# A change to a kernel

A Trainium2 kernel in raw Bass. Each change is traced through the code before it is run; then its result is given, and at the end why.

## The inputs

From the reference program:

~~~python
D_MODEL = 1024
BATCH = 1
SEQ = 512
DEPTH = 1
FOX_HEADS = 4
FOX_HEAD_DIM = D_MODEL // 16
RET_HEADS = 4
RET_HEAD_DIM = D_MODEL // 16
GDN_HEADS = 4
GDN_HEAD_DIM = D_MODEL // 8
FOX_WIDTH = FOX_HEADS * FOX_HEAD_DIM
RET_WIDTH = RET_HEADS * RET_HEAD_DIM
GDN_WIDTH = GDN_HEADS * GDN_HEAD_DIM
D_MIX = FOX_WIDTH + RET_WIDTH + GDN_WIDTH
Q_BLOCK = 128
RET_CHUNK = 128
GDN_CHUNK = 64
CONV_WIDTH = 4
RET_ANGLE_BASE = 10000.0
N_GROUPS = 4
EXPERTS_PER_GROUP = 8
TOP_K_EXPERTS = 2
EXPERT_FF = D_MODEL // 4
NORM_EPS = 1e-6
IN_SPLITS = (FOX_WIDTH, FOX_WIDTH, FOX_WIDTH, FOX_HEADS,
             RET_WIDTH, RET_WIDTH, RET_WIDTH, RET_WIDTH,
             GDN_WIDTH, GDN_WIDTH, GDN_WIDTH, GDN_WIDTH, GDN_HEADS, GDN_HEADS)
D_IN = sum(IN_SPLITS)
kernel_name = "hybrid_fox_retnet_gdn_hmoe"
F32 = jnp.float32
~~~

The reference program's inputs, by name, type and shape:

~~~text
x: float32 [1, 512, 1024]
norm1_w: float32 [1, 1024]
w_in: float32 [1, 1024, 3852]
fox_forget_bias: float32 [1, 4]
gdn_conv_w: float32 [1, 4, 1536]
gdn_a_log: float32 [1, 4]
gdn_dt_bias: float32 [1, 4]
gdn_norm_w: float32 [1, 128]
w_out: float32 [1, 1024, 1024]
norm2_w: float32 [1, 1024]
router_group_w: float32 [1, 1024, 4]
router_group_b: float32 [1, 4]
router_expert_w: float32 [1, 1024, 32]
router_expert_b: float32 [1, 4, 8]
expert_w1: float32 [1, 4, 8, 1024, 256]
expert_w3: float32 [1, 4, 8, 1024, 256]
expert_w2: float32 [1, 4, 8, 256, 1024]
final_norm_w: float32 [1024]
~~~

## The kernel

This version passes the check below. Parts that the changes do not touch are left out, as marked.

~~~python
from contextlib import ExitStack
import math
import numpy as np
import concourse.bass as bass
from concourse import mybir
F32 = mybir.dt.float32
F32R = mybir.dt.float32r
BF16 = mybir.dt.bfloat16
I32 = mybir.dt.int32
U32 = mybir.dt.uint32
ACT = mybir.ActivationFunctionType
ALU = mybir.AluOpType
AX_X = mybir.AxisListType.X
P = 128
D = 1024
S = 512
T = S // P
KC = D // P
HK = KC // 2
NH = 4
HD = 64
GW = NH * P
EPS = 1e-6
NG = 4
EG = 8
NE = NG * EG
FF = 256
CAP = 64
PAIRS = NE // 2
NEG = -1e30
LEVELS = 6
HB = P // 2
FQ, FK, FV, FFG = 0, 256, 512, 768
RQ, RK, RV, RG = 772, 1028, 1284, 1540
GQ, GK, GV, GZ, GA, GB = 1796, 2308, 2820, 3332, 3844, 3848
WMAX = 260
GROUPS = [("n", "zb", GZ + 260, 260), ("n", "fv", FV, 260),
# ... lines 38 to 41 left out
GIDX = {g[1]: i for i, g in enumerate(GROUPS)}
NIN = len(GROUPS)
GR_IN = 2 * NIN
OUTB = [(0, 512), (512, 256), (768, 256)]
NOUT = len(OUTB)
QUARTERS = [(0, 1), (4, 5), (6, 7), (2, 3)]
GRANULES = [(i // 2, i % 2, 2, tuple(range(i % 2 * HK, i % 2 * HK + HK)), GROUPS[i // 2][2], GROUPS[i // 2][3], GROUPS[i // 2][0])
# ... lines 49 to 51 left out
GR = len(GRANULES)
PART_DONE, _at = {}, 0
for _g, (_n, _i, _parts, _, _, _, _kind) in enumerate(GRANULES):
    _at += _i < _parts - 1
    PART_DONE[_g] = _at if _i < _parts - 1 else ("y", _n, (T if _kind == "n" else 2) - 1)
AFTER = {g: [] for g in range(GR_IN)}
# ... lines 58 to 77 left out
FOX = [(u // T, u % T) for u in range(NH // 2 * T)]
NFOX = len(FOX)
KSTEPS = NFOX + 2
WS = {1: 1, 3: 2, 5: 3}
OO = {0: 0, 2: 1, 4: 2, 6: 3}
RS = {0: (0, 0), 1: (0, 2), 3: (2, 0), 4: (2, 2)}
RO = {2: (0, 1), 5: (2,), 6: (3,)}
MT = [4, 5, 6, 7, 2, 3]
PW = [S - j * P for j in range(T)]
POFF = [sum(PW[:j]) for j in range(T)]
# ... lines 88 to 139 left out
ORDER_A, ORDER_B = tensor_orders()
BANK = {}
# ... lines 142 to 152 left out
CONST = {}
# ... lines 154 to 159 left out
NCONST = _at
NSTAY = CONST["tri"][0]
def constant_table():
    c = np.zeros((P, NCONST), np.float32)
    def put(name, v):
        a, n = CONST[name]
        c[:, a:a + n] = np.asarray(v, np.float32).reshape(P, n)
    r = np.arange(P)
    row, col = r[:, None], r[None, :]
# ... lines 169 to 194 left out
    put("iota", np.tile(np.arange(CAP).reshape(4, 16).T.ravel(), (P, 1)))
    put("tok1", pos + 1)
    put("thr", np.tile(np.arange(8) * CAP, (P, 1)))
    put("desc", np.tile(NE - np.arange(NE), (P, 1)))
    put("gdesc", np.tile(NG - np.arange(NG), (P, 1)))
# ... lines 200 to 202 left out
def build(nc, consts, x, n1w, w_in, foxb, convw, alog, dtb, gnw, w_out, n2w, rgw, rgb, rew, reb,
          ew1, ew3, ew2, fnw, out):
    KB = 1024
    BASE = 16512
# ... lines 207 to 209 left out
    RM = R2 + 29 * KB
# ... lines 211 to 215 left out
    R3 = R4 + 20 * KB
    with ExitStack() as ctx:
        def at(name, shape, offset, dt=F32):
            return nc.alloc_sbuf_tensor_at(name, shape, dt, offset=BASE + offset)
        def sem(name):
            return ctx.enter_context(nc.semaphore(name))
        arena = ctx.enter_context(nc.sbuf_tensor("arena", [P, (229344 - BASE) // 4 - 16], F32))
        CT = at("CT", [P, NCONST], C0)
        def const(name, *dims):
            a, n = CONST[name]
            v = CT[:, a:a + n]
            return v if not dims else v.rearrange(dims[0], **dims[1])
        tri, ident, strict = const("tri"), const("ident"), const("strict")
# ... lines 229 to 237 left out
        PDT = at("PDT", [P, 4], q0 + 32)
        PAL = at("PAL", [P, 4], q0 + 64)
        PFB = at("PFB", [P, 4], q0 + 96)
        PRB = at("PRB", [P, NG + NE], q0 + 128)
        PCW = at("PCW", [P, 4, 12], q0 + 288)
        PGN = at("PGN", [P, P], q0 + 480)
# ... lines 244 to 273 left out
        FX = [R9 + (8 + 2 * i) * KB for i in range(6)] + [R1 + (20 + 2 * i) * KB for i in range(6)]
        Sx = [[at(f"Sx{i}{j}", [P, S], FX[j + 2 * i]) for j in range(2)] for i in range(2)]
        Pf = [[at(f"Pf{i}{j}", [P, S], FX[6 + j + 2 * i]) for j in range(2)] for i in range(2)]
        PT = [[at(f"PT{i}{j}", [P, T, P], FX[(4 if i == 0 else 10) + j]) for j in range(2)] for i in range(2)]
        small = at("small", [P, 1024], R9 + 16 * KB)
        attnT = at("attnT", [P, T, NH, P], R5)
        def pair(name, slot):
            return [at(f"{name}{i}", [P, NH, P], R4 + (slot * 2 + i) * 2 * KB) for i in range(2)]
        Nm, Xm, Um, Ym, Dm = (pair(n, i) for i, n in enumerate(("Nm", "Xm", "Um", "Ym", "Dm")))
# ... lines 283 to 285 left out
        def compact(a, n):
            return a.rearrange("p h n -> p (h n)")[:, n * NH * HB:(n + 1) * NH * HB].rearrange("p (h n) -> p h n", h=NH)
        Xc, Uc, Yc = [compact(a, 0) for a in Xm], [compact(a, 1) for a in Xm], [compact(a, 0) for a in Ym]
        UP, DN = slice(0, HB), slice(HB, P)
# ... lines 290 to 306 left out
        def sml(a, n):
            return small[:, a:a + n]
        GAB = sml(0, 32).rearrange("p (t n) -> p t n", t=T)
        FFT = sml(32, 16).rearrange("p (t n) -> p t n", t=T)
# ... lines 311 to 318 left out
        pb = [ctx.enter_context(nc.psum_tensor(f"bank{i}", [P, 512], F32)) for i in range(8)]
# ... lines 320 to 341 left out
        def psum(name):
            return pb[BANK[name][0]]
        def part(a, g):
            n, w = len(GRANULES[g][3]), GRANULES[g][5]
            if n == HK:
                return a[:, :, 0:w]
            return a.rearrange("p c n -> p (c n)")[:, 0:n * w].rearrange("p (c n) -> p c n", c=n)
        def out_chunks(n):
            c0, w = OUTB[n]
            return range(c0 // P, (c0 + w) // P)
        def vb4(name, r=slice(0, P)):
            return psum(name)[r, 0:NH * HB].rearrange("p (h n) -> p h n", h=NH)
        def wait_full(e, name):
            b, n = BANK[name]
            e.wait_ge(full[b], n + 1)
        def wait_read(e, name):
            b, n = BANK[name]
            e.wait_ge(free[b], n + 1)
        def release(ins, name):
            return ins.then_inc(free[BANK[name][0]], 1)
        tcol = {"v0": 8, "v1": 10, "k0": 4, "k1": 6, "q0": 0, "q1": 2}
        CONVN = {"v0": 0, "v1": 2, "k0": 4, "k1": 6, "q0": 8, "q1": 10}
        x2 = at("x2", [P, T, D], R3)
# ... lines 365 to 369 left out
        rtA = at("rtA", [P, 1024], R3 + 32 * KB)
        rtB = at("rtB", [P, 1024], R3 + 36 * KB)
# ... lines 372 to 381 left out
        oy = [at(f"oy{i}", [P, D], oy0 + 4 * i * KB) for i in range(3)]
        assert oy0 + 12 * KB <= q0
        sa = at("sa", [P, FF], R3 + 28 * KB)
        hid = at("hid", [P, 2, P], R3 + 29 * KB)
        hidT = at("hidT", [P, 2, P], R3 + 30 * KB)
        sel = at("sel", [P, T, 2, CAP], R3 + 36 * KB)
        ix0 = R3 + 41 * KB + 192
        emp = at("emp", [P, 1], ix0)
        dst_i = [at(f"dst{i}", [P, 1], ix0 + 32 * (i + 1), I32) for i in range(3)]
        tok_i = [at(f"tok{i}", [P, 1], ix0 + 32 * (i + 4), I32) for i in range(3)]
        dsts = at("dsts", [P, PAIRS], ix0 + 224, I32)
        assert ix0 + 224 + 16 * PAIRS <= 229344 - BASE
        TG = at("TG", [P, T, PAIRS, 4], R3 + 38 * KB)
        slot = at("slot", [P, PAIRS, 3], ix0 + 224 + 4 * PAIRS)
# ... lines 396 to 402 left out
        rv4 = lambda a, n, w: (rtA if n == 0 else rtB)[:, a:a + T * w].rearrange("p (t n) -> p t n", t=T)
        Wt, rank, oh1, oh2, LG = rv4(0, 0, NE), rv4(128, 0, NE), rv4(256, 0, NE), rv4(384, 0, NE), rv4(512, 0, NG + NE)
        r1 = lambda i: rtA[:, 656 + 4 * i:660 + 4 * i]
        gm, gmx, gsum, gp, m1, m2, mm1, e2, den, gate0, gate1, ss2, r2, ssf, rf = (r1(i) for i in range(15))
        ssp = rtA[:, 740:756]
        Mc = rtA[:, 760:760 + (T + 1) * NE]
        cmax = rtA[:, 720:721]
        npf = rtA[:, 721:722]
        npi = at("npi", [P, 1], R3 + 32 * KB + 4 * 736, I32)
        ml, t32, M32, ge = rv4(0, 1, NE), rv4(128, 1, NE), rv4(256, 1, NE), rv4(384, 1, NG)
        us = rv4(956, 0, PAIRS)
        goh, gd, pen, t8 = rv4(400, 1, NG), rv4(940, 0, NG), rv4(432, 1, NG), rtB[:, 448:456]
        cbd = nc.dram_tensor("cbd", [2, NH * T, P], F32, kind="Internal")
        h2d = nc.dram_tensor("h2d", [S, D], F32, kind="Internal")
        yd = nc.dram_tensor("yd", [2 * S, D], F32, kind="Internal")
        w1v = ew1.rearrange("(a q) p n -> q p a n", a=2)
        w3v = ew3.rearrange("(a q) p n -> q p a n", a=2)
        w2v = ew2[0].rearrange("(a g) e (p c) d -> (g e) p a (c d)", a=2, c=2)
# ... lines 421 to 428 left out
        w2_full = [sem(f"w2_full{i}") for i in range(3)]
        sel_ready = sem("sel_ready"); idx_full = sem("idx_full"); idx_ready = sem("idx_ready"); gathered = [sem(f"gathered{i}") for i in range(3)]
        xt_full = sem("xt_full"); xt_ready = sem("xt_ready"); up_full = sem("up_full"); gate_full = sem("gate_full"); sa_ready = sem("sa_ready"); loop_self = sem("loop_self"); next_rank = sem("next_rank"); pool_step = sem("pool_step")
        hid_ready = sem("hid_ready"); ht_full = sem("ht_full"); ht_ready = sem("ht_ready")
        oyA = sem("oyA"); oyB = sem("oyB"); scattered = [sem(f"scattered{i}") for i in range(3)]; s_fn = sem("s_fn")
        s_y = [sem(f"s_y{t}") for t in range(T)]
        s_zero = sem("s_zero"); zero_set = sem("zero_set"); gw_ready = sem("gw_ready"); gw_full = sem("gw_full")
        selt_full = sem("selt_full"); last_full = sem("last_full"); yy_done = sem("yy_done")
        LAST = [(0, 1), (2, 3), (4, 7), (5, 6)]
        acc_done = sem("acc_done")
        ssf_done = sem("ssf_done"); fin_done = sem("fin_done")
        def third(p, u):
            return p * (6 if u % 3 == 0 else 5) + u // 3
        def passes(e, unit, start, stop=None):
            start(0)
            e.wait_ge(route_done, 1)
            n = e.value_load(npi[0:1, 0:1], min_val=1, max_val=S // CAP)
            with e.Fori(0, n) as p:
                for u in range(PAIRS):
                    unit(p, u)
                if stop is not None:
                    stop(p)
                e.sem_inc(pass_done, 1)
                with e.If(p + 1 < n):
                    start(p + 1)
            return n
        def col(a, q):
            return a[:, bass.ds(q, 1)] if not isinstance(q, int) else a[:, q:q + 1]
        block = ctx.enter_context(nc.Block())
        @block.sync
        def _(sp):
# ... lines 460 to 465 left out
            def granule(g):
                if g >= 3:
                    sp.wait_ge(wlo_done, g - 2)
                _, _, _, chunks, c0, w, _ = GRANULES[g]
                src = w_in[0] if g < GR_IN else w_out[0]
                sp.dma_start(part(raw[g % 3], g),
                             src[chunks[0] * P:(chunks[-1] + 1) * P, c0:c0 + w].rearrange("(c p) n -> p c n", p=P)
                             ).then_inc(raw_full[g % 3], 16)
# ... lines 474 to 483 left out
            def columns_out():
                sp.wait_ge(cum_done, 2)
                sp.dma_start(cbd.ap()[0].rearrange("n p -> p n"), c8,
                             allow_slow_non_contiguous=True).then_inc(s_bw, 16)
                sp.dma_start(cbd.ap()[1].rearrange("n p -> p n"), cum[:, 0:16],
                             allow_slow_non_contiguous=True).then_inc(s_bw, 16)
            def keys_in():
                sp.dma_start(cB8[:, :, :].rearrange("p h n -> p (h n)"), cbd.ap()[0:1].rearrange("o n p -> o (n p)").broadcast_to([P, NH * S])
                             ).then_inc(s_cB, 16)
            def rows_in(t):
                sp.dma_start(gB[t], cbd.ap()[1:2, NH * t:NH * (t + 1), :].rearrange("o (a b) n -> o a b n", a=2).broadcast_to([P, 2, 2, P])
                             ).then_inc(s_gB[t], 16)
            sp.wait_ge(zero_set, 1)
            for g in range(3, GR_IN + 4):
                granule(g)
# ... lines 499 to 508 left out
                if 4 <= g < 12:
                    sp.dma_start(yd.ap().rearrange("(a p) d -> a p d", p=P)[g - 4], zt[:, :]).then_inc(s_zero, 16)
            sp.wait_ge(mixg_done, NH)
            for t in range(T):
                sp.dma_start(x2[:, t, :], x[0, t * P:(t + 1) * P, :]).then_inc(s_x2, 16)
            sp.dma_start(n2p[:, :], n2w[0].rearrange("(c p) -> p c", p=P),
                         allow_slow_non_contiguous=True).then_inc(s_rw, 16)
            sp.dma_start(rw[:, :, 0:NG], rgw[0].rearrange("(c p) g -> p c g", p=P)).then_inc(s_rw, 16)
            sp.dma_start(rw[:, :, NG:], rew[0].rearrange("(c p) g -> p c g", p=P)).then_inc(s_rw, 16)
            def load_w1(u):
                sp.dma_start(w1[u % 4][:, :, :], w1v[u]).then_inc(w1_full[u % 4], 16)
            def load_w3(u):
                sp.dma_start(w3[u % 3][:, :, :], w3v[u]).then_inc(w3_full[u % 3], 16)
            def load_w2(u):
                sp.dma_start(w2[u % 3][:, :, :], w2v[u]).then_inc(w2_full[u % 3], 16)
# ... lines 524 to 534 left out
            for n in range(NOUT):
# ... lines 536 to 540 left out
                cs = slice(OUTB[n][0], sum(OUTB[n]))
                sp.dma_start(h2d.ap().rearrange("(t p) d -> p t d", p=P)[:, :, cs], x2[:, :, cs]).then_inc(s_h2d, 16)
            sp.wait_ge(slots_freed, 3)
            load_w1(2)
            load_w3(2)
            load_w2(2)
            sp.wait_ge(s_h2d, 16 * NOUT)
            sp.wait_ge(ssp_done, 1)
            wait_read(sp, ("hT", KC - 2))
            wait_read(sp, ("hT", KC - 1))
            load_w1(3)
            sp.wait_ge(route_done, 1)
            n = sp.value_load(npi[0:1, 0:1], min_val=1, max_val=S // CAP)
            with sp.Fori(0, n) as p:
                for u in range(PAIRS - 3):
                    U = p * PAIRS + u
                    if u == 0:
# ... lines 558 to 584 left out
        def _(pe):
            order = {0: list(ORDER_A), 1: list(ORDER_B)}
            def begin(name):
                b, n = BANK[name]
                assert order[b // 4].pop(0) == name, name
                if n:
                    pe.wait_ge(free[b], n)
                return pb[b]
            def end(ins, name):
                ins.then_inc(full[BANK[name][0]], 1)
# ... lines 595 to 626 left out
            def four(name, f):
                ps = begin(name)
                for h in range(NH):
                    o = ps[:, h * P:(h + 1) * P]
                    m = f(h, o)
                end(m, name)
            def blocks(name, f, parts=(UP, DN)):
                ps = begin(name)
                for h in range(NH):
                    for r in parts:
                        m = f(h, r, ps[r, h * HB:(h + 1) * HB])
                end(m, name)
            def mm(o, l, r):
                return pe.matmul(o, l, r, start=True, stop=True)
# ... lines 641 to 791 left out
            def attention_tile(b):
                wait_read(pe, ("fO", T + b))
            def turn_mixed(q):
                for c in QUARTERS[q]:
                    if c == 2:
                        pe.wait_ge(mixr_done, 1)
                    elif c >= 4:
                        pe.wait_ge(mixg_done, c - 3)
                    four(("mT", c), lambda t, o: pe.transpose(o, mix[:, t, c * P:(c + 1) * P], ident))
# ... lines 801 to 807 left out
            def turn_x2(n, i):
                c = out_chunks(n)[i]
                for t in range(T):
                    wait_read(pe, ("y", NIN + n, t))
                four(("hT", c), lambda t, o: pe.transpose(o, x2[:, t, c * P:(c + 1) * P], ident))
            def logits(n, i):
                c = out_chunks(n)[i]
                ps = begin(("lg",)) if c == 0 else psum(("lg",))
                if c == 0:
                    pe.wait_ge(rw_ready, 1)
                wait_read(pe, ("hT", c))
                for t in range(T):
                    m = pe.matmul(ps[:, t * (NG + NE):(t + 1) * (NG + NE)], x2T[:, c, t * P:(t + 1) * P],
                                  rw[:, c, :], start=(c == 0 and t == 0), stop=(c == KC - 1),
                                  skip_group_check=True)
                if c == KC - 1:
                    end(m, ("lg",))
# ... lines 825 to 827 left out
                granule(GR_IN + 2 * n + 3, between=lambda b: logits(n - 1, b) if b < some else None)
            some = len(out_chunks(NOUT - 1))
            for i in range(some):
                turn_x2(NOUT - 1, i)
            for i in range(some):
                logits(NOUT - 1, i)
            pe.wait_ge(m_done, 1)
            name = ("rank",)
            ps = begin(name)
            for t in range(T):
                w = (T - 1 - t) * NE
                pe.matmul(ps[:, t * NE:(t + 1) * NE], rankb[:, :], Mb[:, t * NE:(t + 1) * NE], start=(t == 0), stop=False,
                          skip_group_check=True)
                if t < T - 1:
                    pe.matmul(ps[:, (t + 1) * NE:T * NE], onesb[:, :],
                              Mb[:, t * NE:(t + 1) * NE].unsqueeze(1).broadcast_to([P, T - 1 - t, NE]),
                              start=False, stop=False, skip_group_check=True)
            for t in range(T):
                m = pe.matmul(ps[:, T * NE:(T + 1) * NE], onesb[:, :], Mb[:, t * NE:(t + 1) * NE], start=False,
                              stop=(t == T - 1), skip_group_check=True)
            end(m, name)
            def indices(U, q):
                pe.wait_ge(sel_ready, U + 1)
                pe.wait_ge(idx_ready, U + 1)
                for t in range(T):
                    w = 4 if q or not isinstance(U, int) else 2
                    m = pe.matmul(pb[0][:, 0:w], sel[:, t, :, :], TG[:, t, q:q + 1, 0:w], start=(t == 0), stop=(t == T - 1))
                m.then_inc(idx_full, 1)
                if w == 2:
                    pe.wait_ge(gw_ready, 1)
                    for t in range(T):
                        m = pe.matmul(pb[0][:, 2:4], sel[:, t, :, :], TG[:, t, q:q + 1, 2:4], start=(t == 0), stop=(t == T - 1),
                                      skip_group_check=True)
                    m.then_inc(gw_full, 1)
            def turn(U, s, use):
                pe.wait_ge(gathered[s], use * 16 + 16)
                pe.wait_ge(xt_ready, 2 * U + 2)
                for c in range(KC):
                    m = pe.transpose(pb[1 + c // 4][:, (c % 4) * P:(c % 4 + 1) * P], xg[s][:, c * P:(c + 1) * P], ident)
                m.then_inc(xt_full, 1)
            def start(p):
                indices(p * PAIRS, 0)
                indices(p * PAIRS + 1, 1)
                turn(p * PAIRS, 0, p * 6)
            def unit(p, u):
                U, s = p * PAIRS + u, u % 3
                pe.wait_ge(xt_ready, 2 * U + 4)
                pe.wait_ge(w1_full[u % 4], (p * 4 + u // 4) * 16 + 16)
                pe.wait_ge(sa_ready, U + 1)
                for c in range(KC):
                    for e in range(2):
                        r = slice(e * CAP, (e + 1) * CAP)
                        m = pe.matmul(pb[3][r, 0:FF], xT[:, c, r], w1[u % 4][:, e, c * FF:(c + 1) * FF],
                                      start=(c == 0), stop=(c == KC - 1), skip_group_check=True)
                m.then_inc(gate_full, 1)
                if u == 0:
                    indices(U + 2, 2)
                if u == PAIRS - 1:
                    pe.wait_ge(idx_ready, U + 2)
                    for t in range(T):
                        m = pe.transpose(pb[0][:, t * P:(t + 1) * P], sel[:, t, :, :].rearrange("p a n -> p (a n)"), ident)
                    m.then_inc(selt_full, 1)
                pe.wait_ge(w3_full[s], third(p, u) * 16 + 16)
                pe.wait_ge(hid_ready, U + 1)
                for c in range(KC):
                    for e in range(2):
                        r = slice(e * CAP, (e + 1) * CAP)
                        m = pe.matmul(pb[7][r, 0:FF], xT[:, c, r], w3[s][:, e, c * FF:(c + 1) * FF],
                                      start=(c == 0), stop=(c == KC - 1), skip_group_check=True)
                m.then_inc(up_full, 1)
                if u + 1 < PAIRS:
                    turn(U + 1, (u + 1) % 3, third(p, u + 1))
                pe.wait_ge(hid_ready, U + 2)
                pe.wait_ge(ht_ready, U + 1)
                for c in range(2):
                    m = pe.transpose(pb[4][:, c * P:(c + 1) * P], hid[:, c, :], ident)
                m.then_inc(ht_full, 1)
                if u + 3 < PAIRS:
                    indices(U + 3, u + 3)
                pe.wait_ge(ht_ready, U + 2)
                pe.wait_ge(w2_full[s], third(p, u) * 16 + 16)
                pe.wait_ge(oyA, U + 1)
                pe.wait_ge(oyB, U + 1)
                for n in range(2):
                    for c in range(2):
                        for e in range(2):
                            r = slice(e * CAP, (e + 1) * CAP)
                            m = pe.matmul(pb[5 + n][r, :], hidT[:, c, r],
                                          w2[s][:, e, c * D + n * 512:c * D + (n + 1) * 512],
                                          start=(c == 0), stop=(c == 1), skip_group_check=True)
                m.then_inc(slots_freed, 1)
# ... lines 919 to 925 left out
        def weight_high(e, g):
            e.wait_ge(raw_full[g % 3], 16 * (g // 3 + 1))
            if g >= 2:
                used = PART_DONE[g - 2]
                if isinstance(used, int):
                    e.wait_ge(half_used, used)
                else:
                    wait_full(e, used)
            e.activation(part(whi[g % 2], g), part(raw[g % 3], g), ACT.Copy).then_inc(whi_done, 1)
        @block.scalar
        def _(act):
            cnt = [0]
            def link(ins):
                cnt[0] += 1
                ins.then_inc(act_self, 1)
                act.wait_ge(act_self, cnt[0])
# ... lines 942 to 1016 left out
            def task(k):
# ... lines 1018 to 1029 left out
                elif k[0] == "ssT" and k[1] == 1:
                    act.wait_ge(ss_read, 2)
                    act.activation(rks, ssk, ACT.Sqrt, bias=eps)
                    act.activation(rqs[:, :], ssq, ACT.Sqrt, scale=float(P), bias=const("eps128")).then_inc(root_done, 1)
                elif k[0] == "decx":
                    for t in (k[1], k[1] + 1):
# ... lines 1036 to 1128 left out
            def squares_and_columns(n):
                for t in range(T):
                    wait_read(act, ("y", NIN + n, t))
                    for j in range(OUTB[n][0] // 256, sum(OUTB[n]) // 256):
                        link(act.activation(sqj[:, :], x2[:, t, j * 256:(j + 1) * 256], ACT.Square,
                                            accum_out=ssp[:, 4 * t + j:4 * t + j + 1]))
                if n == NOUT - 1:
                    act.sem_inc(ssp_done, 1)
                for c in list(out_chunks(n))[:1 if n == NOUT - 1 else None]:
                    name = ("hT", c)
                    wait_full(act, name)
                    release(act.activation(x2T[:, c, :], psum(name)[:, :], ACT.Copy), name)
# ... lines 1141 to 1149 left out
            act.wait_ge(rexp_in, 1)
            act.activation(gd, gd, ACT.Exp).then_inc(rexp_done, 1)
            act.wait_ge(rexp_in, 2)
            act.activation(e2, mm1, ACT.Exp).then_inc(rexp_done, 1)
            act.activation(PDT[0:1, 0:1], eps[0:1, :], ACT.Silu)
            def turned(U):
                act.wait_ge(xt_full, U + 2)
                act.wait_ge(up_full, U + 1)
                for c in range(HK):
                    m = act.activation(xT[:, c, :], pb[1][:, c * P:(c + 1) * P], ACT.Copy, scale=n2p[:, c:c + 1])
                m.then_inc(xt_ready, 1)
            def unit(p, u):
                U, s = p * PAIRS + u, u % 3
                act.wait_ge(gate_full, U + 2)
                act.activation(sa[:, :], pb[3][:, 0:FF], ACT.Silu, scale=slot[:, u, 0:1]).then_inc(sa_ready, 1)
                if u == PAIRS - 1:
                    act.wait_ge(selt_full, p + 1)
                    act.activation(selT[:, :], pb[0][:, :], ACT.Copy)
                act.wait_ge(ht_full, U + 2)
                act.activation(hidT[:, :, :], pb[4][:, 0:2 * P].rearrange("p (c n) -> p c n", n=P), ACT.Copy).then_inc(ht_ready, 1)
                if u + 1 < PAIRS:
                    turned(U + 1)
# ... lines 1172 to 1179 left out
        def _(pool):
            cnt = [0]
            def link(ins):
                cnt[0] += 1
                ins.then_inc(pool_self, 1)
                pool.wait_ge(pool_self, cnt[0])
            def weight_low(g):
                pool.wait_ge(whi_done, g + 1)
                pool.tensor_tensor(part(wlo[g % 2], g), part(raw[g % 3], g), part(whi[g % 2], g).bitcast(F32),
                                   ALU.subtract).then_inc(wlo_done, 1)
            def bc(m):
                return m.unsqueeze(1).broadcast_to([P, NH, P])
# ... lines 1192 to 1211 left out
            def masked(t):
                i = t % 2
                pool.wait_ge(d_exp, t + 1)
                pool.tensor_tensor(Ym[i][:, :, :], Dm[i][:, :, :], bc(strict), ALU.mult).then_inc(ds_ready, 1)
                pool.tensor_tensor(Dm[i][:, :, :], Dm[i][:, :, :], bc(tri), ALU.mult).then_inc(di_ready, 1)
# ... lines 1217 to 1254 left out
            for k in range(3):
                pool.dma_start(oy[k][:, 0:KC], fnw.rearrange("(p c) -> p c", c=KC)).then_inc(scattered[k], 16)
            pool.wait_ge(s_h2d, 16 * NOUT)
            def gather(U, s):
                pool.wait_ge(idx_ready, U + 2)
                pool.sem_inc(pool_step, 1)
                pool.indirect_dma_start(xg[s][:, :], None, h2d.ap()[:, :],
                                        bass.IndirectOffsetOnAxis(ap=tok_i[s][:, 0:1].bitcast(U32), axis=0),
                                        bounds_check=S - 1, oob_is_err=False).then_inc(gathered[s], 16)
            def scatter(U, s):
                pool.wait_ge(oyA, U + 2)
                pool.wait_ge(oyB, U + 2)
                pool.sem_inc(pool_step, 1)
                pool.indirect_dma_start(yd.ap()[:, :],
                                        bass.IndirectOffsetOnAxis(ap=dst_i[s][:, 0:1].bitcast(U32), axis=0),
                                        oy[s][:, :], None, bounds_check=2 * S - 1, oob_is_err=False).then_inc(scattered[s], 16)
            def unit(p, u):
                U, s = p * PAIRS + u, u % 3
                if u < PAIRS - 1:
                    scatter(U, s)
                if u + 3 < PAIRS:
                    gather(U + 3, s)
            def start(p):
                if not isinstance(p, int):
                    scatter(p * PAIRS - 1, 0)
                for k in range(3):
                    gather(p * PAIRS + k, k)
# ... lines 1282 to 1286 left out
        def _(dve):
            cnt = [0]
            def link(ins):
                cnt[0] += 1
                ins.then_inc(dve_self, 1)
                dve.wait_ge(dve_self, cnt[0])
            def v4(name):
                return psum(name)[:, :].rearrange("p (h n) -> p h n", h=NH)
            dve.memset(rs[0:1, 0:1], 1.0).then_inc(one_set, 1)
            dve.memset(zt[:, :], 0.0).then_inc(zero_set, 1)
            for i in range(2):
                dve.memset(Um[i][DN, :, UP], 0.0)
# ... lines 1299 to 1472 left out
            for k in range(KSTEPS):
                if k < NFOX:
                    pr, t = FOX[k]
                    w = (t + 1) * P
                    for i in range(2):
# ... lines 1478 to 1489 left out
                        dve.wait_ge(free[BANK[name][0]], BANK[name][1] + 1)
                        dve.tensor_scalar(nmx[:, u:u + 1], mx[:, u:u + 1], -float(HD ** -0.5), None, ALU.mult).then_inc(sx_ready, 1)
                if k in WS:
                    n = WS[k]
# ... lines 1494 to 1545 left out
            def gate_step(h):
                for t in range(T):
                    m = mix[:, t, GW + h * P:GW + (h + 1) * P]
                    j = dve.scalar_tensor_tensor(out=m, in0=kbg[:, t, h, :], scalar=rn[:, 4 * t + h:4 * t + h + 1],
                                                 in1=m, op0=ALU.mult, op1=ALU.mult)
                j.then_inc(mixg_done, 1)
            def retention_step():
                for t in range(T):
                    for h in range(NH):
                        m = mix[:, t, 256 + h * HD:256 + (h + 1) * HD]
                        j = dve.scalar_tensor_tensor(out=m, in0=oret[:, t, h * HD:(h + 1) * HD],
                                                     scalar=ssx4[:, 4 * t + h:4 * t + h + 1],
                                                     in1=m, op0=ALU.mult, op1=ALU.mult)
                j.then_inc(mixr_done, 1)
            def low_part(c):
                name = ("mT", c)
                dve.wait_ge(hhi_done, 2 * T + MT.index(c) + 1)
                release(dve.tensor_tensor(hLo[:, c, :], psum(name)[:, :], hHi[:, c, :].bitcast(F32), ALU.subtract), name)
# ... lines 1564 to 1595 left out
            dve.wait_ge(ss2_done, 1)
            dve.reciprocal(r2, ss2).then_inc(r2_done, 1)
            name = ("lg",)
            wait_full(dve, name)
# ... lines 1600 to 1604 left out
            def top(src, desc, mx_, one, scratch, n):
                b = lambda a: a.unsqueeze(2).broadcast_to([P, T, n])
                link(dve.tensor_reduce(mx_, src, AX_X, ALU.max))
                link(dve.tensor_tensor(scratch, src, b(mx_), ALU.is_equal))
                link(dve.tensor_tensor(scratch, scratch, desc.unsqueeze(1).broadcast_to([P, T, n]), ALU.mult))
                link(dve.tensor_reduce(gmx, scratch, AX_X, ALU.max))
                link(dve.tensor_tensor(one, scratch, b(gmx), ALU.is_equal))
            gl, el = LG[:, :, 0:NG], LG[:, :, NG:]
            top(gl, const("gdesc"), gm, goh, ge, NG)
            dve.tensor_tensor(gd, gl, gm.unsqueeze(2).broadcast_to([P, T, NG]), ALU.subtract).then_inc(rexp_in, 1)
            link(dve.tensor_scalar(pen, goh, -1.0, -NEG, ALU.add, ALU.mult))
            link(dve.tensor_tensor(ml.rearrange("p t (g e) -> p t g e", g=NG), el.rearrange("p t (g e) -> p t g e", g=NG),
                                   pen.unsqueeze(3).broadcast_to([P, T, NG, EG]), ALU.add))
            top(ml, const("desc"), m1, oh1, t32, NE)
            link(dve.scalar_tensor_tensor(out=ml, in0=oh1, scalar=3 * NEG, in1=ml, op0=ALU.mult, op1=ALU.add))
            top(ml, const("desc"), m2, oh2, t32, NE)
            link(dve.tensor_tensor(M32, oh1, oh2, ALU.add))
            dve.tensor_copy(Mb[:, :].rearrange("p (t n) -> p t n", t=T), M32).then_inc(m_done, 1)
            dve.tensor_tensor(mm1, m2, m1, ALU.subtract).then_inc(rexp_in, 1)
            link(dve.tensor_scalar(t32, M32, -8.0 * S, 8.0 * S, ALU.mult, ALU.add))
            dve.tensor_copy(TG[:, :, :, 1], r2.unsqueeze(2).broadcast_to([P, T, PAIRS]))
            b1 = const("tok1").unsqueeze(2).broadcast_to([P, T, NE])
            link(dve.scalar_tensor_tensor(out=Wt, in0=oh2, scalar=float(S), in1=b1, op0=ALU.mult, op1=ALU.add))
            link(dve.tensor_tensor(Wt, Wt, M32, ALU.mult))
            w4 = Wt.rearrange("p t (a u) -> p t a u", a=2)
            link(dve.tensor_tensor(TG[:, :, :, 0], w4[:, :, 0, :], w4[:, :, 1, :], ALU.add))
            name = ("rank",)
            wait_full(dve, name)
            link(dve.tensor_tensor(rank, psum(name)[:, 0:T * NE].rearrange("p (t n) -> p t n", t=T), t32, ALU.add))
            def passes_needed():
                link(dve.tensor_reduce(cmax, psum(("rank",))[:, T * NE:(T + 1) * NE], AX_X, ALU.max))
                link(dve.tensor_scalar(t8, const("thr"), cmax, None, ALU.is_lt))
                link(dve.tensor_reduce(npf, t8, AX_X, ALU.add))
                dve.tensor_copy(npi[:, :], npf).then_inc(route_done, 1)
            def choice_weights():
                dve.wait_ge(rexp_done, 1)
                link(dve.tensor_reduce(gsum, gd, AX_X, ALU.add))
                link(dve.reciprocal(gp, gsum))
                dve.wait_ge(rexp_done, 2)
                link(dve.tensor_scalar(den, e2, 1.0, None, ALU.add))
                link(dve.reciprocal(den, den))
                link(dve.tensor_tensor(gate0, gp, den, ALU.mult))
                link(dve.tensor_tensor(gate1, gate0, e2, ALU.mult))
            def gate_columns():
                h1, h2 = (a.rearrange("p t (a u) -> p t a u", a=2) for a in (oh1, oh2))
                g0, g1 = (g.unsqueeze(2).broadcast_to([P, T, PAIRS]) for g in (gate0, gate1))
                link(dve.tensor_tensor(TG[:, :, :, 3], h1[:, :, 0, :], h1[:, :, 1, :], ALU.add))
                link(dve.tensor_tensor(us, h2[:, :, 0, :], h2[:, :, 1, :], ALU.add))
                link(dve.tensor_tensor(us, us, g1, ALU.mult))
                link(dve.tensor_tensor(TG[:, :, :, 2], TG[:, :, :, 3], g0, ALU.mult))
                link(dve.tensor_tensor(us, us, TG[:, :, :, 2], ALU.add))
                dve.tensor_tensor(TG[:, :, :, 2], us, TG[:, :, :, 1], ALU.mult).then_inc(gw_ready, 1)
            def one_hots(U, q):
                dve.wait_ge(idx_full, U + 1)
                r4 = rank.rearrange("p t (a u) -> p t a u", a=2)
                ev = r4[:, :, :, q:q + 1]
                it = const("iota").unsqueeze(1).broadcast_to([P, 2 * T, CAP]).rearrange("p (t e) n -> p t e n", t=T)
                dve.tensor_tensor(sel[:, :, :, :], it, ev.broadcast_to([P, T, 2, CAP]), ALU.is_equal).then_inc(sel_ready, 1)
            def entries(U, q, s, turned):
                dve.wait_ge(idx_full, U + 2)
                link2(dve.tensor_scalar(emp[:, :], pb[0][:, 0:1], 0.0, 4.0 * 2 * S, ALU.is_equal, ALU.mult), U * 2 + 1)
                w = 3 if q or not isinstance(U, int) else 1
                dve.tensor_copy(slot[:, q, 0:w], pb[0][:, 1:1 + w])
                link2(dve.scalar_tensor_tensor(out=col(dsts, q), in0=pb[0][:, 0:1], scalar=-1.0, in1=emp[:, :],
                                               op0=ALU.add, op1=ALU.add), U * 2 + 2)
                dve.wait_ge(xt_full, turned + 1)
                dve.tensor_scalar(tok_i[s][:, :], col(dsts, q), (S - 1) | (4 * S), None, ALU.bitwise_and).then_inc(idx_ready, 1)
            def turned(U):
                dve.wait_ge(xt_full, U + 2)
                dve.wait_ge(up_full, U + 1)
                dve.tensor_tensor(xT[:, 4:8, :], pb[2][:, :].rearrange("p (c n) -> p c n", n=P),
                                  n2p[:, 4:8].unsqueeze(2).broadcast_to([P, HK, P]), ALU.mult).then_inc(xt_ready, 1)
            def link2(ins, n):
                ins.then_inc(loop_self, 1)
                dve.wait_ge(loop_self, n)
            def unit(p, u):
                U, s = p * PAIRS + u, u % 3
                dve.wait_ge(sa_ready, U + 2)
                dve.wait_ge(up_full, U + 2)
                dve.wait_ge(ht_full, U + 1)
                v = lambda a: a.rearrange("q (p c) -> q p c", c=2)
                dve.scalar_tensor_tensor(out=hid[:, :, :].rearrange("q c p -> q p c"), in0=v(pb[7][:, 0:FF]),
                                         scalar=slot[:, u, 1:2], in1=v(sa[:, :]), op0=ALU.mult,
                                         op1=ALU.mult).then_inc(hid_ready, 1)
                if u + 1 < PAIRS:
                    turned(U + 1)
                if u + 3 < PAIRS:
                    entries(U + 3, u + 3, s, U + 1)
                if u + 4 < PAIRS:
                    one_hots(U + 4, u + 4)
                dve.wait_ge(slots_freed, U + 4)
                dve.wait_ge(scattered[s], third(p, u) * 16 + 16)
                dve.tensor_copy(dst_i[s][:, :], dsts[:, u:u + 1])
                for i, done in enumerate((oyA, oyB)):
                    cs = slice(i * 512, (i + 1) * 512)
                    dve.scalar_tensor_tensor(out=oy[s][:, cs], in0=xg[s][:, cs], scalar=slot[:, u, 2:3], in1=pb[5 + i][:, :],
                                             op0=ALU.mult, op1=ALU.add).then_inc(done, 1)
            def stop(p):
                dve.tensor_scalar(rank, rank, -float(CAP), None, ALU.add).then_inc(next_rank, 1)
                dve.wait_ge(next_rank, p + 1)
            def start(p):
                for k in range(3):
                    one_hots(p * PAIRS + k, k)
                    if isinstance(p, int) and k == 0:
                        choice_weights()
                    entries(p * PAIRS + k, k, k, p * PAIRS)
                    if isinstance(p, int) and k == 0:
                        gate_columns()
                        dve.wait_ge(gw_full, 1)
                        dve.tensor_copy(slot[:, 0, 1:3], pb[0][:, 2:4])
                        passes_needed()
                    if k == 1:
                        turned(p * PAIRS)
                one_hots(p * PAIRS + 3, 3)
            passes(dve, unit, start, stop)
            dve.wait_ge(s_fn, 16)
            def finish(t):
                dve.wait_ge(ssf_done, 2 * t + 2)
                dve.reciprocal(rf[:, t:t + 1], ssf[:, t:t + 1]).then_inc(rf_done, 1)
                dve.wait_ge(rf_done, t + 1)
                dve.scalar_tensor_tensor(out=yt[t][:, 1, :], in0=yt[t][:, 0, :], scalar=rf[:, t:t + 1], in1=fnb[:, :],
                                         op0=ALU.mult, op1=ALU.mult).then_inc(fin_done, 1)
# ... lines 1727 to 1740 left out
_INS = ["x", "norm1_w", "w_in", "fox_forget_bias", "gdn_conv_w", "gdn_a_log", "gdn_dt_bias", "gdn_norm_w", "w_out",
        "norm2_w", "router_group_w", "router_group_b", "router_expert_w", "router_expert_b",
        "expert_w1", "expert_w3", "expert_w2", "final_norm_w"]
_OUTS = [((1, S, D), "float32")]
def kernel(**inputs):
# ... lines 1746 to 1752 left out
    args = [nc.dram_tensor("const_dram", table.shape, _mybir.dt.from_np(table.dtype), kind="ExternalInput").ap()]
    for name in _INS:
# ... lines 1755 to 1759 left out
        args.append(nc.dram_tensor(f"in_{name}_dram", a.shape, _mybir.dt.from_np(a.dtype), kind="ExternalInput").ap())
    for i, (shape, dtype) in enumerate(_OUTS):
        dt = _mybir.dt.from_np(_np.dtype(dtype))
        args.append(nc.dram_tensor(f"out_{i}_dram", shape, dt, kind="ExternalOutput").ap())
# ... lines 1764 to 1767 left out
~~~

## The check

Each version is built for the chip and then run in the instruction-level simulator with its race detector on. The run must end, and the outputs must be finite and agree with the reference within bounds. A version can fail by a data race, a semaphore race, a deadlock, NaN or inf, wrong values, a read of memory that it has not written, or a refusal by the build. The simulator fills memory that was never written with NaN and refuses most reads of bytes that still belong to an earlier tile. The race detector takes semaphore waits and drains, with what follows from them, as order. Queue order serves between TensorE's matmuls and transposes, except in the row-tile case below; on another engine it does not order a compute instruction's write after an earlier compute instruction's read, whatever the distance. It also counts as data races, when nothing orders them, two engines on one PSUM bank and 32-partition quadrant, reads included; two matmuls from different row tiles of one tiling mode into one bank and quadrant; and two Pool instructions in which different Q7 cores both read or both write the same 16 partitions, the cores being counted from each operand's start partition. A wait on an engine's compute instruction covers its earlier compute instructions. Most reads of SBUF or PSUM bytes last written under another tensor's name are refused, padding included.

## Change 1, to the kernel above

~~~diff
--- before.py
+++ after.py
@@ -385,6 +385,7 @@
         hid = at("hid", [P, 2, P], R3 + 29 * KB)
         hidT = at("hidT", [P, 2, P], R3 + 30 * KB)
         sel = at("sel", [P, T, 2, CAP], R3 + 36 * KB)
+        sel1 = at("sel1", [P, T, 2, CAP], R3 + 29 * KB)
         ix0 = R3 + 41 * KB + 192
         emp = at("emp", [P, 1], ix0)
         dst_i = [at(f"dst{i}", [P, 1], ix0 + 32 * (i + 1), I32) for i in range(3)]
@@ -409,9 +410,9 @@
         cmax = rtA[:, 720:721]
         npf = rtA[:, 721:722]
         npi = at("npi", [P, 1], R3 + 32 * KB + 4 * 736, I32)
-        ml, t32, M32, ge = rv4(0, 1, NE), rv4(128, 1, NE), rv4(256, 1, NE), rv4(384, 1, NG)
+        ml, t32, M32, ge = rv4(0, 1, NE), rv4(128, 1, NE), rv4(512, 0, NE), rv4(384, 1, NG)
         us = rv4(956, 0, PAIRS)
-        goh, gd, pen, t8 = rv4(400, 1, NG), rv4(940, 0, NG), rv4(432, 1, NG), rtB[:, 448:456]
+        goh, gd, pen, t8 = rv4(400, 1, NG), rv4(940, 0, NG), rv4(432, 1, NG), rtA[:, 724:732]
         cbd = nc.dram_tensor("cbd", [2, NH * T, P], F32, kind="Internal")
         h2d = nc.dram_tensor("h2d", [S, D], F32, kind="Internal")
         yd = nc.dram_tensor("yd", [2 * S, D], F32, kind="Internal")
@@ -432,7 +433,7 @@
         hid_ready = sem("hid_ready"); ht_full = sem("ht_full"); ht_ready = sem("ht_ready")
         oyA = sem("oyA"); oyB = sem("oyB"); scattered = [sem(f"scattered{i}") for i in range(3)]; s_fn = sem("s_fn")
         s_y = [sem(f"s_y{t}") for t in range(T)]
-        s_zero = sem("s_zero"); zero_set = sem("zero_set"); gw_ready = sem("gw_ready"); gw_full = sem("gw_full")
+        s_zero = sem("s_zero"); zero_set = sem("zero_set"); gw_ready = sem("gw_ready")
         selt_full = sem("selt_full"); last_full = sem("last_full"); yy_done = sem("yy_done")
         LAST = [(0, 1), (2, 3), (4, 7), (5, 6)]
         acc_done = sem("acc_done")
@@ -548,6 +549,7 @@
             sp.wait_ge(ssp_done, 1)
             wait_read(sp, ("hT", KC - 2))
             wait_read(sp, ("hT", KC - 1))
+            sp.wait_ge(xt_full, 2)
             load_w1(3)
             sp.wait_ge(route_done, 1)
             n = sp.value_load(npi[0:1, 0:1], min_val=1, max_val=S // CAP)
@@ -831,6 +833,11 @@
                 turn_x2(NOUT - 1, i)
             for i in range(some):
                 logits(NOUT - 1, i)
+            idb = ident.bitcast(BF16)
+            def keep_running(n):
+                for _ in range(n):
+                    pe.matmul(pb[3][:, 0:256], idb[:, 0:P], idb[:, 0:256], start=True, stop=True)
+            keep_running(56)
             pe.wait_ge(m_done, 1)
             name = ("rank",)
             ps = begin(name)
@@ -846,19 +853,23 @@
                 m = pe.matmul(ps[:, T * NE:(T + 1) * NE], onesb[:, :], Mb[:, t * NE:(t + 1) * NE], start=False,
                               stop=(t == T - 1), skip_group_check=True)
             end(m, name)
-            def indices(U, q):
+            keep_running(8)
+            def first_rows():
+                pe.wait_ge(sel_ready, 1)
+                pe.wait_ge(xt_ready, 2)
+                for c in range(KC):
+                    for t in range(T):
+                        m = pe.matmul(pb[1 + c // 4][:, (c % 4) * P:(c % 4 + 1) * P], x2[:, t, c * P:(c + 1) * P],
+                                      sel[:, t, :, :], start=(t == 0), stop=(t == T - 1), skip_group_check=True)
+                m.then_inc(xt_full, 1)
+            def indices(U, q, rows=sel, at=0):
                 pe.wait_ge(sel_ready, U + 1)
-                pe.wait_ge(idx_ready, U + 1)
+                if at == 0:
+                    pe.wait_ge(idx_ready, U + 1)
                 for t in range(T):
-                    w = 4 if q or not isinstance(U, int) else 2
-                    m = pe.matmul(pb[0][:, 0:w], sel[:, t, :, :], TG[:, t, q:q + 1, 0:w], start=(t == 0), stop=(t == T - 1))
+                    m = pe.matmul(pb[0][:, at:at + 4], rows[:, t, :, :], TG[:, t, q:q + 1, 0:4], start=(t == 0), stop=(t == T - 1),
+                                  skip_group_check=True)
                 m.then_inc(idx_full, 1)
-                if w == 2:
-                    pe.wait_ge(gw_ready, 1)
-                    for t in range(T):
-                        m = pe.matmul(pb[0][:, 2:4], sel[:, t, :, :], TG[:, t, q:q + 1, 2:4], start=(t == 0), stop=(t == T - 1),
-                                      skip_group_check=True)
-                    m.then_inc(gw_full, 1)
             def turn(U, s, use):
                 pe.wait_ge(gathered[s], use * 16 + 16)
                 pe.wait_ge(xt_ready, 2 * U + 2)
@@ -866,9 +877,15 @@
                     m = pe.transpose(pb[1 + c // 4][:, (c % 4) * P:(c % 4 + 1) * P], xg[s][:, c * P:(c + 1) * P], ident)
                 m.then_inc(xt_full, 1)
             def start(p):
-                indices(p * PAIRS, 0)
-                indices(p * PAIRS + 1, 1)
-                turn(p * PAIRS, 0, p * 6)
+                if isinstance(p, int):
+                    first_rows()
+                    pe.wait_ge(gw_ready, 1)
+                    indices(0, 0)
+                    indices(1, 1, sel1, 4)
+                else:
+                    indices(p * PAIRS, 0)
+                    indices(p * PAIRS + 1, 1)
+                    turn(p * PAIRS, 0, p * 6)
             def unit(p, u):
                 U, s = p * PAIRS + u, u % 3
                 pe.wait_ge(xt_ready, 2 * U + 4)
@@ -1622,15 +1639,16 @@
             dve.tensor_copy(Mb[:, :].rearrange("p (t n) -> p t n", t=T), M32).then_inc(m_done, 1)
             dve.tensor_tensor(mm1, m2, m1, ALU.subtract).then_inc(rexp_in, 1)
             link(dve.tensor_scalar(t32, M32, -8.0 * S, 8.0 * S, ALU.mult, ALU.add))
-            dve.tensor_copy(TG[:, :, :, 1], r2.unsqueeze(2).broadcast_to([P, T, PAIRS]))
-            b1 = const("tok1").unsqueeze(2).broadcast_to([P, T, NE])
-            link(dve.scalar_tensor_tensor(out=Wt, in0=oh2, scalar=float(S), in1=b1, op0=ALU.mult, op1=ALU.add))
-            link(dve.tensor_tensor(Wt, Wt, M32, ALU.mult))
-            w4 = Wt.rearrange("p t (a u) -> p t a u", a=2)
-            link(dve.tensor_tensor(TG[:, :, :, 0], w4[:, :, 0, :], w4[:, :, 1, :], ALU.add))
             name = ("rank",)
             wait_full(dve, name)
             link(dve.tensor_tensor(rank, psum(name)[:, 0:T * NE].rearrange("p (t n) -> p t n", t=T), t32, ALU.add))
+            def token_columns():
+                dve.tensor_copy(TG[:, :, :, 1], r2.unsqueeze(2).broadcast_to([P, T, PAIRS]))
+                b1 = const("tok1").unsqueeze(2).broadcast_to([P, T, NE])
+                link(dve.scalar_tensor_tensor(out=Wt, in0=oh2, scalar=float(S), in1=b1, op0=ALU.mult, op1=ALU.add))
+                link(dve.tensor_tensor(Wt, Wt, M32, ALU.mult))
+                w4 = Wt.rearrange("p t (a u) -> p t a u", a=2)
+                link(dve.tensor_tensor(TG[:, :, :, 0], w4[:, :, 0, :], w4[:, :, 1, :], ALU.add))
             def passes_needed():
                 link(dve.tensor_reduce(cmax, psum(("rank",))[:, T * NE:(T + 1) * NE], AX_X, ALU.max))
                 link(dve.tensor_scalar(t8, const("thr"), cmax, None, ALU.is_lt))
@@ -1654,18 +1672,18 @@
                 link(dve.tensor_tensor(TG[:, :, :, 2], TG[:, :, :, 3], g0, ALU.mult))
                 link(dve.tensor_tensor(us, us, TG[:, :, :, 2], ALU.add))
                 dve.tensor_tensor(TG[:, :, :, 2], us, TG[:, :, :, 1], ALU.mult).then_inc(gw_ready, 1)
-            def one_hots(U, q):
-                dve.wait_ge(idx_full, U + 1)
+            def one_hots(U, q, rows=sel):
+                if rows is sel:
+                    dve.wait_ge(idx_full, U + 1)
                 r4 = rank.rearrange("p t (a u) -> p t a u", a=2)
                 ev = r4[:, :, :, q:q + 1]
                 it = const("iota").unsqueeze(1).broadcast_to([P, 2 * T, CAP]).rearrange("p (t e) n -> p t e n", t=T)
-                dve.tensor_tensor(sel[:, :, :, :], it, ev.broadcast_to([P, T, 2, CAP]), ALU.is_equal).then_inc(sel_ready, 1)
-            def entries(U, q, s, turned):
+                dve.tensor_tensor(rows[:, :, :, :], it, ev.broadcast_to([P, T, 2, CAP]), ALU.is_equal).then_inc(sel_ready, 1)
+            def entries(U, q, s, turned, at=0):
                 dve.wait_ge(idx_full, U + 2)
-                link2(dve.tensor_scalar(emp[:, :], pb[0][:, 0:1], 0.0, 4.0 * 2 * S, ALU.is_equal, ALU.mult), U * 2 + 1)
-                w = 3 if q or not isinstance(U, int) else 1
-                dve.tensor_copy(slot[:, q, 0:w], pb[0][:, 1:1 + w])
-                link2(dve.scalar_tensor_tensor(out=col(dsts, q), in0=pb[0][:, 0:1], scalar=-1.0, in1=emp[:, :],
+                link2(dve.tensor_scalar(emp[:, :], pb[0][:, at:at + 1], 0.0, 4.0 * 2 * S, ALU.is_equal, ALU.mult), U * 2 + 1)
+                dve.tensor_copy(slot[:, q, 0:3], pb[0][:, at + 1:at + 4])
+                link2(dve.scalar_tensor_tensor(out=col(dsts, q), in0=pb[0][:, at:at + 1], scalar=-1.0, in1=emp[:, :],
                                                op0=ALU.add, op1=ALU.add), U * 2 + 2)
                 dve.wait_ge(xt_full, turned + 1)
                 dve.tensor_scalar(tok_i[s][:, :], col(dsts, q), (S - 1) | (4 * S), None, ALU.bitwise_and).then_inc(idx_ready, 1)
@@ -1695,6 +1713,8 @@
                 dve.wait_ge(slots_freed, U + 4)
                 dve.wait_ge(scattered[s], third(p, u) * 16 + 16)
                 dve.tensor_copy(dst_i[s][:, :], dsts[:, u:u + 1])
+                if u == 0:
+                    dve.wait_ge(gathered[0], third(p, 0) * 16 + 16)
                 for i, done in enumerate((oyA, oyB)):
                     cs = slice(i * 512, (i + 1) * 512)
                     dve.scalar_tensor_tensor(out=oy[s][:, cs], in0=xg[s][:, cs], scalar=slot[:, u, 2:3], in1=pb[5 + i][:, :],
@@ -1703,18 +1723,23 @@
                 dve.tensor_scalar(rank, rank, -float(CAP), None, ALU.add).then_inc(next_rank, 1)
                 dve.wait_ge(next_rank, p + 1)
             def start(p):
-                for k in range(3):
-                    one_hots(p * PAIRS + k, k)
-                    if isinstance(p, int) and k == 0:
-                        choice_weights()
-                    entries(p * PAIRS + k, k, k, p * PAIRS)
-                    if isinstance(p, int) and k == 0:
-                        gate_columns()
-                        dve.wait_ge(gw_full, 1)
-                        dve.tensor_copy(slot[:, 0, 1:3], pb[0][:, 2:4])
-                        passes_needed()
-                    if k == 1:
-                        turned(p * PAIRS)
+                if isinstance(p, int):
+                    one_hots(0, 0)
+                    one_hots(1, 1, sel1)
+                    token_columns()
+                    choice_weights()
+                    gate_columns()
+                    passes_needed()
+                    turned(0)
+                    entries(0, 0, 0, 0)
+                    entries(1, 1, 1, 0, 4)
+                else:
+                    for k in range(2):
+                        one_hots(p * PAIRS + k, k)
+                        entries(p * PAIRS + k, k, k, p * PAIRS)
+                    turned(p * PAIRS)
+                one_hots(p * PAIRS + 2, 2)
+                entries(p * PAIRS + 2, 2, 2, p * PAIRS)
                 one_hots(p * PAIRS + 3, 3)
             passes(dve, unit, start, stop)
             dve.wait_ge(s_fn, 16)
~~~

### Trace

1. Hunks in order.
- `sel1`: new, 2 KiB at `R3 + 29 KB`, over `hid` and `hidT`.
- `M32` moves to `rtA` 512..639, `t8` to `rtA` 724..731.
- `gw_full` is dropped.
- SP gains `wait_ge(xt_full, 2)` before `load_w1(3)`.
- PE gains `keep_running(56)` and `keep_running(8)`, which are bf16 matmuls into `pb[3][:, 0:256]`.
- PE gains `first_rows` (reads `x2` and `sel`, writes `pb[1]`, `pb[2]`).
- `indices` gains `rows` and `at`, always four columns, with the `idx_ready` wait only for `at == 0`.
- PE `start` splits into a first pass and later passes.
- DVE: `token_columns` moves; `one_hots` and `entries` gain arguments; `unit` gains a `gathered[0]` wait at u = 0; `start` is reordered.

2. `sel1` spans bytes 29 to 31 KB past `R3`: T·2·CAP·4 = 2048. `hid` is 29..30 KB and `hidT` 30..31 KB. Could either be written while PE reads `sel1`? DVE writes `hid` in `unit(0,0)`, after `entries(1, 1, 1, 0, 4)` waited `idx_full` 3, which follows PE's last `sel1` read. ACT writes `hidT` after `ht_full` 2, a later PE increment. Each later read follows a full write under its own name. This closes.

3. `M32` covers `LG` (512..655). The last `LG` reads are `gd` from `gl` and `ml` from `el`. Both precede several `link` waits, and a wait on a DVE instruction covers earlier ones, so the write-after-read is ordered. `M32` no longer sits in `rtB` 256..383, which `sel` covers, so its read in `token_columns` after `one_hots(0, 0)` stays intact. `t8` at 724..731 lies between `npf` (721) and `npi` (736). `t32` in `rtB` is last read by the linked `rank` add, before `sel` is written. No overlap is found.

4. Is `x2` still intact for `first_rows`? SP's `load_w1(3)`, the load that previously followed the last `x2` readers, now also waits `xt_full` 2. ACT and DVE wait `xt_full` U + 2 = 2 for U = 0, so that semaphore starts from one increment and `first_rows` makes it 2. Gathers follow `entries`, which now follow `turned(0)` and so `xt_full` 2. SP's wait needs `sel_ready` 1 and `xt_ready` 2 on PE, neither of which needs `w1[3]`, so no cycle appears. Shapes: stationary `x2` 128×128, moving `sel` 128 columns, output 128 dimensions by 128 slots, the layout the transposes gave.

5. `keep_running` reads `ident` bitcast to 256 bf16 columns: legal operands and a 1 KiB output in one bank. Is bank 3 still being read? The preceding code waits for the reads of every `y` and `hT`. Which banks `lg` and `rank` hold is decided by `tensor_orders` and the `BANK` lines, which are left out; no finding is drawn there.

6. Gather bookkeeping. `turn(0)` used to wait `gathered[0]` 16. `unit(0, 0)` on DVE now waits `gathered[0] >= third(0,0)*16+16` = 16 before reading `xg[0]`. In pass p the value is 96p + 16, matching six gathers of slot 0 per pass. Gather 3 is issued after `scatter(0, 0)` waited `oyA` 2, so it cannot feed that wait. The `xg` read is ordered.

7. `tok_i[0]`: `entries(3, 3, 0, 1)` rewrites it with `xt_full` 2 in its own wait, which no longer implies `gathered[0]`. It comes before the new `gathered[0]` wait. However, `turned(1)` ahead of it waits `xt_full` 3, and PE's `turn(1)` waits `gathered[1]` 16, a DMA that Pool issues after gather 0. The Trainium skill's DMA page says each engine's semaphore write lands only after every earlier write from that engine, and SWDGE posts on all 16. That makes the chip order plausible, though how the detector credits it is not shown. This remains a possible second race.

8. The index bank in the first pass. PE runs:
`indices(0, 0)`: `sel_ready` 1, `idx_ready` 1 (the starting increment), four matmuls into `pb[0][:, 0:4]`, `idx_full` becomes 2.
`indices(1, 1, sel1, 4)`: waits `sel_ready` 2, skips the wait under `if at == 0`, then four matmuls into `pb[0][:, 4:8]`, `idx_full` becomes 3.
The values follow from the old order, where `one_hots(1, 1)` waited `idx_full` 2 after a single `indices` call.

9. DVE meanwhile: `one_hots(0,0)`, `one_hots(1,1,sel1)` bring `sel_ready` to 2. Then come `token_columns`, `choice_weights`, `gate_columns` (`gw_ready` 1), `passes_needed`, `turned(0)` on `xt_full` 2, and `entries(0, 0, 0, 0)`, which waits `idx_full` 2 and reads `pb[0][:, 0:1]` into `emp`, `pb[0][:, 1:4]` into `slot` and `pb[0][:, 0:1]` into `dsts`. Does anything hold PE's second group until those reads end? `sel_ready` 2 was already met long before, and the only candidate, `idx_ready` 2, is bypassed. Does anything hold DVE until PE's second group ends? `idx_full` 3 is waited only in `entries(1, ...)`, after these reads. `xt_full` 2 precedes both groups. Neither direction is ordered.

10. Could disjoint columns excuse it? Columns 0..3 and 4..7 of `pb[0]` share one 2 KiB bank, on all 128 partitions and so in all four quadrants. The Trainium skill's PSUM page states that a TensorE write and a VectorE read in one bank and quadrant collide even at different addresses. The old form used a second group in this bank only after `gw_ready`, which DVE raised after `entries(0)`. The bits are harmless: group 0 is complete when the second `start=True` clears them.

11. Later users of `pb[0]`: `indices(2, 2)` waits `idx_ready` 3, after `entries(1)`; `selT` is guarded by `idx_ready` U + 2. For p > 0 each `indices` call again has `at == 0` and its wait. The unordered pair exists only in the first pass, which every run executes.

12. Ranking: the `pb[0]` conflict between PE's `sel1` matmuls and DVE's `entries(0)` reads follows from printed lines on every schedule and comes before `unit(0, 0)`. The `tok_i[0]` question is weaker and of the same kind. Values would probably be right in a benign interleaving, so the detector is expected to report an unordered PSUM bank access first.

Verdict before the run: it fails with a data race (chance of passing: 6 in 100).

### Result

The version failed with a data race.

~~~text
PsumBankConflict: PSUM bank conflict (core 0): DVE READ(bank0) and the earlier PE WRITE(bank0) both use PSUM bank 0, partitions 0-31, and nothing orders them: the earlier instruction is PE instruction #2492 and engine DVE is only synchronized with PE instructions through #2488.
Prior Instruction I-3553 :  PE Matmult out=[dt.float32@bank0_set+4:[[512, 128], [1, 4]]] in=[dt.float32@TG_174_set+196:[[256, 128], [1, 4]], dt.float32@sel1_165_set+384:[[512, 128], [1, 128]]] start_tensor_calc=False stop_tensor_calc=True tile_size=(128, 128) tile_position=(0, 0)  update:S[idx_full]++1
Current Instruction I-7079 : DVE TensorScalarPtr wait:S[idx_full]>=2 out=[dt.float32@emp_166_set:[[1, 128], [1, 1]]] in=[dt.float32@bank0_set:[[512, 128], [1, 1]], 0, 4096] op0=AluOpType.is_equal reverse0=False op1=AluOpType.mult reverse1=False apply_transpose=False is_tensor_scalar_addr=False is_scalar_tensor_tensor=False is_tensor_tensor_scan=False negate_second_output=False  update:S[loop_self]++1
~~~

## Trying a fix

Step 9 found this. I-3553 is the last `sel1` matmul, writing columns 4..7; I-7079 is the `emp` read in `entries(0, 0, 0, 0)`. Its `idx_full` 2 covers PE only through #2488; the second group ends at #2492. Restoring PE's `idx_ready` 2 wait orders them.

~~~diff
--- before.py
+++ after.py
@@ -865,6 +865,5 @@
             def indices(U, q, rows=sel, at=0):
                 pe.wait_ge(sel_ready, U + 1)
-                if at == 0:
-                    pe.wait_ge(idx_ready, U + 1)
+                pe.wait_ge(idx_ready, U + 1)
                 for t in range(T):
                     m = pe.matmul(pb[0][:, at:at + 4], rows[:, t, :, :], TG[:, t, q:q + 1, 0:4], start=(t == 0), stop=(t == T - 1),
@@ -1707,4 +1706,6 @@
                 if u + 1 < PAIRS:
                     turned(U + 1)
+                if u == 0:
+                    dve.wait_ge(gathered[0], third(p, 0) * 16 + 16)
                 if u + 3 < PAIRS:
                     entries(U + 3, u + 3, s, U + 1)
@@ -1714,6 +1715,4 @@
                 dve.wait_ge(scattered[s], third(p, u) * 16 + 16)
                 dve.tensor_copy(dst_i[s][:, :], dsts[:, u:u + 1])
-                if u == 0:
-                    dve.wait_ge(gathered[0], third(p, 0) * 16 + 16)
                 for i, done in enumerate((oyA, oyB)):
                     cs = slice(i * 512, (i + 1) * 512)
~~~

PE's second group now follows every bank 0 read of `entries(0)`. The same wait puts the `slot` write before `gate_full` 2 and ACT's scale read, which `turned(0)` alone did not order. The earlier `gathered[0]` wait protects `tok_i[0]` from `entries(3)`. No cycle appears: `entries(0)` needs only `idx_full` 2, and gather 0 needs only `idx_ready` 2. Left-out placements under `sel1` and bank 3 remain the main risk. Chance of passing: 83 in 100.

The patched version passed the check.

The run confirms that the three hunks together pass the check; none was tested alone, and the patched version was not run on a chip. The restored wait cures the bank fault, giving up the second group's overlap with `entries(0)`. The forecast's two "only"s are false: `entries(0)` also waits `xt_full` 1, and `pool.wait_ge(s_h2d, 16 * NOUT)` precedes gather 0. No other printed place needs the bank repair.

## Why change 1 failed

The rule is in the check's description and in the Trainium skill's PSUM page: two engines' accesses to one bank and quadrant conflict unless something orders them, even at different columns. The page reports `PSUM_COLLISION` and mostly wrong reads when accesses overlap, so a run on a chip can go wrong too. Before the change, PE waited for `idx_ready` in every `indices` call, and DVE's `turned(0)` came after `entries(1)`, so `xt_ready` also vouched for the `slot` writes.

The trace in hindsight. The forecast before the first run was right. Steps 8 to 10 decided it: the bypassed `idx_ready` 2, the `idx_full` 2 wait, and columns 0..3 against 4..7 of one bank. One word of step 9 is false: `idx_full` 3 is not waited only in `entries(1, ...)`, since `one_hots(2, 2)` waits for it as well. That wait comes later, so the finding stands. The trace missed the unordered `slot[:, 0, 0:1]` read on ACT, although step 9 lists `turned(0)` before `entries(0, 0, 0, 0)`. Step 5 rested on left-out bank lines and drew no finding. For the `tok_i[0]` doubt of step 7, the patched version has the wait ahead of `entries(3)`; its pass does not show whether the earlier order was a fault.

To carry over. When matmul groups are issued back to back into different columns of one PSUM bank and quadrant, check that each reader on another engine waits for the last group, or that the later group waits for the reader. When work is moved ahead of a semaphore increment or behind it, recheck every reader that relied on that increment.
